# A change to a kernel

A Trainium2 kernel in Tile for eight cores. Each change is traced through the code before it is run; then its result is given, and at the end why.

## The inputs

From the reference program:

~~~python
D_MODEL = 1024
BATCH = 1
SEQ = 512
DEPTH = 2
CHUNK = 64
N_META = 16
SSM_GROUP = 16
SSM_GROUPS = D_MODEL // SSM_GROUP
SSM_STATE = 64
SSM_DT_MIN = 1e-3
SSM_DT_MAX = 1e-1
N_HEADS = 16
N_KV_HEADS = 4
HEAD_DIM = 64
Q_PER_KV = N_HEADS // N_KV_HEADS
WINDOW = 128
WINDOW_CHUNKS = WINDOW // CHUNK
QKV_DIM = (N_HEADS + 2 * N_KV_HEADS) * HEAD_DIM
D_FF = -(-8 * D_MODEL // (3 * 256)) * 256
RMS_EPS = 1e-5
NEG_INF = -1e30
kernel_name = "interleaved_s5_swa_sink_hybrid"
_drawn_inputs = setup_float32
def setup_float32(seed: int = 0) -> dict:
    key = jax.random.key(0)
    ks = jax.random.split(key, 24)
    n_ssm = (DEPTH + 1) // 2
    n_att = DEPTH // 2
    f32 = jnp.float32
    nrm = lambda k, shape, s: jax.random.normal(k, shape, f32) * s
    n_idx = jnp.arange(SSM_STATE, dtype=f32)
    return {
        "x": nrm(ks[0], (BATCH, SEQ, D_MODEL), 1.0),
        "meta_tokens": nrm(ks[1], (N_META, D_MODEL), 1.0),
        "ln_mix": 1.0 + nrm(ks[2], (DEPTH, D_MODEL), 0.02),
        "ln_ffn": 1.0 + nrm(ks[3], (DEPTH, D_MODEL), 0.02),
        "ssm_lam_re": -0.5 + nrm(ks[4], (n_ssm, SSM_GROUPS, SSM_STATE), 0.01),
        "ssm_lam_im": math.pi * n_idx[None, None, :] + nrm(ks[5], (n_ssm, SSM_GROUPS, SSM_STATE), 0.01),
        "ssm_log_dt": jax.random.uniform(ks[6], (n_ssm, SSM_GROUPS), f32,
                                         minval=math.log(SSM_DT_MIN), maxval=math.log(SSM_DT_MAX)),
        "ssm_b_re": nrm(ks[7], (n_ssm, SSM_GROUPS, SSM_STATE, SSM_GROUP), (2 * SSM_GROUP) ** -0.5),
        "ssm_b_im": nrm(ks[8], (n_ssm, SSM_GROUPS, SSM_STATE, SSM_GROUP), (2 * SSM_GROUP) ** -0.5),
        "ssm_c_re": nrm(ks[9], (n_ssm, SSM_GROUPS, SSM_GROUP, SSM_STATE), SSM_STATE ** -0.5),
        "ssm_c_im": nrm(ks[10], (n_ssm, SSM_GROUPS, SSM_GROUP, SSM_STATE), SSM_STATE ** -0.5),
        "ssm_d": nrm(ks[11], (n_ssm, D_MODEL), 1.0),
        "ssm_w_glu_a": nrm(ks[12], (n_ssm, D_MODEL, D_MODEL), D_MODEL ** -0.5),
        "ssm_w_glu_b": nrm(ks[13], (n_ssm, D_MODEL, D_MODEL), D_MODEL ** -0.5),
        "attn_w_qkv": nrm(ks[14], (n_att, D_MODEL, QKV_DIM), D_MODEL ** -0.5),
        "attn_b_qkv": nrm(ks[15], (n_att, QKV_DIM), 0.02),
        "attn_sinks": nrm(ks[16], (n_att, N_HEADS), 0.5),
        "attn_w_o": nrm(ks[17], (n_att, N_HEADS * HEAD_DIM, D_MODEL), (N_HEADS * HEAD_DIM) ** -0.5),
        "attn_b_o": nrm(ks[18], (n_att, D_MODEL), 0.02),
        "ffn_w_gate": nrm(ks[19], (DEPTH, D_MODEL, D_FF), D_MODEL ** -0.5),
        "ffn_w_up": nrm(ks[20], (DEPTH, D_MODEL, D_FF), D_MODEL ** -0.5),
        "ffn_w_down": nrm(ks[21], (DEPTH, D_FF, D_MODEL), D_FF ** -0.5),
        "ln_f": 1.0 + nrm(ks[22], (D_MODEL,), 0.02),
    }
def setup_float32(seed=0):
    import zlib
    import numpy as np
    out = dict(_drawn_inputs(seed))
    spreads = {}
    factors = {'ln_mix': 5.061,
     'ln_ffn': 2.93,
     'ssm_lam_re': 64.0,
     'attn_b_qkv': 2.863,
     'attn_sinks': 64.0,
     'attn_b_o': 19.821,
     'ln_f': 7.964}
    for name, (base, spread) in spreads.items():
        noise = np.random.default_rng([zlib.crc32(name.encode()), seed]).standard_normal(out[name].shape)
        drawn = base * np.exp(spread * noise) if base else spread * noise
        out[name] = __import__('jax').numpy.asarray(drawn.astype(out[name].dtype))
    for name, factor in factors.items():
        out[name] = (out[name] * factor).astype(out[name].dtype)
    return out
def setup_inputs():
    return {k: jnp.asarray(v).astype(jnp.bfloat16) for k, v in setup_float32(0).items()}
~~~

## The kernel

This version passes the check below. Parts that the changes do not touch are left out, as marked.

~~~python
import math
import concourse.bass as bass
from concourse import mybir
ALL = ("core_a", "core_b", "hbm")
G8 = [list(range(8))]
BF = mybir.dt.bfloat16
F32 = mybir.dt.float32
HF = mybir.dt.float16
AF = mybir.ActivationFunctionType
OP = mybir.AluOpType
AX = mybir.AxisListType
D = 1024
T = 8
NCH = 66
TOK = ((0, 144), (144, 128), (272, 128), (400, 128))
DF = 352
EPS = 1e-5
MAGIC = 12582912.0
NS = 3
class Bank:
    def __init__(self, shape, dt, name):
        self.shape, self.dt, self.name, self.t = shape, dt, name, None
    def __call__(self):
        return self.t
class Eng:
    last = None
    def __init__(self, e):
        self.e = e
    def __getattr__(self, name):
        f = getattr(self.e, name)
        def call(*a, **k):
            Eng.last = f(*a, **k)
            return Eng.last
        return call
class Op:
    pass
class Sched:
    LAT = 0.13
    ENGS = ("IN", "PE", "ACT", "DVE", "POOL", "SP")
    def __init__(self, psp):
        self.psp, self.ops, self.writer, self.readers, self.m = psp, [], {}, {}, 0
    def __call__(self, eng, cost, outs, ins, fn, dma=0.0):
        op = Op()
        op.eng, op.cost, op.fn, op.dma, op.m, op.seq = eng, cost, fn, dma, self.m, len(self.ops)
        op.deps, op.users, op.banks, op.outk = set(), [], [], [getattr(k, 'name', k) for k in outs]
        for k in ins:
            if k in self.writer:
                op.deps.add(self.writer[k])
            self.readers.setdefault(k, []).append(op)
        for k in outs:
            if k in self.writer:
# ... lines 52 to 56 left out
        for d in op.deps:
            d.users.append(op)
        for k in list(outs) + list(ins):
            b = k[0] if isinstance(k, tuple) else k
            if isinstance(b, Bank) and b not in op.banks:
                op.banks.append(b)
        self.ops.append(op)
    def plan(self, prio, spare, ahead):
        left, bank, of_m = {}, {}, {}
        avail = {e: [] for e in self.ENGS}
        for op in self.ops:
            op.n, op.ready = len(op.deps), 0.0
            of_m[op.m] = of_m.get(op.m, 0) + 1
            for b in op.banks:
                left[b] = left.get(b, 0) + 1
            if op.n == 0:
                avail[op.eng].append(op)
        free_at = {i: 0.0 for i in range(8)}
        eng_free = {e: 0.0 for e in self.ENGS}
        dma_free = end = 0.0
        work = {}
        order = []
        while len(order) < len(self.ops):
            lead = min(m for m, c in of_m.items() if c)
            best = None
# ... lines 82 to 134 left out
    def emit(self):
        if PLAN:
            return self.replay()
        for op in reversed(self.ops):
            op.tail = op.cost + op.dma + max((u.tail + self.LAT for u in op.users), default=0.0)
        best = None
        for w in (0.0, 4.0, 8.0, 12.0, 16.0, 24.0, 40.0, 100.0):
            for spare in (0, 2):
                for ahead in (0.0, 0.4, 0.8):
                    r = self.plan(lambda op: w * op.m - op.tail, spare, ahead)
                    if r and (best is None or r[0] < best[0]):
                        best = r + ((w, spare, ahead),)
        end, order, bank, how = best
        end, order, bank = self.plan(lambda op: how[0] * op.m - op.tail, how[1], how[2])
        Sched.last = order
        Sched.bankmap = bank
        done, loads, pool = [], [], None
        for op in order:
            for b in op.banks:
                if b.t is None:
                    b.t = self.psp.tile(b.shape, b.dt, name=b.name, tag=f"bank{bank[b]}")
            Eng.last = None
            op.ins = op.fn()
            if op.eng != "POOL":
                op.ins = Eng.last
            if op.eng == "POOL" and op.ins is not None:
                if pool is not None:
                    self.hold(op.ins, pool)
                pool = op.ins
            if op.eng == "SP":
                gate = [d for d in done if d.end <= op.start]
                if gate:
                    self.hold(op.ins, max(gate, key=lambda d: d.end).ins)
                if op.dma > 0.1:
                    if len(loads) >= 3:
                        self.hold(op.ins, loads[-3])
                    loads.append(op.ins)
            elif op.eng in ("PE", "ACT", "DVE") and op.ins is not None:
                done.append(op)
    def replay(self):
# ... lines 175 to 182 left out
        for op in Sched.last:
            for b in op.banks:
                if b.t is None:
                    b.t = self.psp.tile(b.shape, b.dt, name=b.name, tag=f"bank{banks[ids[b]]}")
# ... lines 187 to 201 left out
PLAN = None
# ... lines 203 to 225 left out
PARTS = ((0, 34), (34, 32))
def bc(ap, axis, n):
    ap = ap.unsqueeze(axis)
    shape = list(ap.shape)
    shape[axis] = n
    return ap.to_broadcast(shape)
def kernel(tc, ins, outs):
    nc = tc.nc
    from contextlib import ExitStack
    with ExitStack() as st:
        sb = st.enter_context(tc.sbuf_pool(name="sb", bufs=1))
        ps = st.enter_context(tc.psum_pool(name="ps", bufs=1))
        build(tc, nc, ins, outs[0], sb, ps)
def build(tc, nc, ins, out, sb, psp):
    pe, ve, ac, po, sy = (Eng(e) for e in (nc.tensor, nc.vector, nc.scalar, nc.gpsimd, nc.sync))
    def S(shape, dt, name):
        return sb.tile(shape, dt, name=name)
    def X(shape, dt, name, tag):
        return sb.tile(shape, dt, name=name, tag=tag)
    def tt(eng, o, a, b, op):
        return eng.tensor_tensor(out=o, in0=a, in1=b, op=op)
    def ts(eng, o, a, s1, s2, op0, op1=OP.bypass):
        return eng.tensor_scalar(out=o, in0=a, scalar1=s1, scalar2=s2, op0=op0, op1=op1)
    def stt(o, a, s, b, op0, op1):
        return ve.scalar_tensor_tensor(out=o, in0=a, scalar=s, in1=b, op0=op0, op1=op1)
    def act(o, i, f, **k):
        return ac.activation(out=o, in_=i, func=f, **k)
    def mm(o, l, r, start, stop):
        return pe.matmul(o, l, r, start=start, stop=stop)
# ... lines 255 to 261 left out
    AGP = "R p f -> S p R f"
# ... lines 263 to 317 left out
    JT = S([128, 128], BF, "JT")
# ... lines 319 to 333 left out
    def hold(dma, ins):
        tc.add_manual_dep(dma.ins, ins.ins.name, mybir.DependencyInfo(mybir.DependencyClass.Sync, mybir.DependencyReason.DATA),
                          reason="paces the loads between the exchanges")
    o = Sched(psp)
    o.hold = hold
    cnt = [0]
    def Bk(shape, dt, name):
        cnt[0] += 1
        return Bank(shape, dt, f"{name}_{cnt[0]}")
# ... lines 343 to 348 left out
    def mms(out, pairs, ncol, outs, ins):
        def go():
            ps_, o_ = pairs(), out()
            for i, (l, r) in enumerate(ps_):
                last = mm(o_, l, r, i == 0, i == len(ps_) - 1)
            return last
        o("PE", ncol, outs, ins, go)
    def table(name, cost=1.28):
        o("ACT", cost, ["tab"], [], lambda: ac.preload_act_table_set(name))
    for k_, t_ in (("lam", 3.0), ("ldt", 2.8), ("xs", 4.2), ("sp", 4.4), ("tab", 2.0), ("braw", 5.0), ("rows", 6.5), ("craw", 6.0)):
        o("IN", t_, [k_], [], lambda: None)
    after = []
    def load(key, dma, dst, src, cost=0.5):
        o("SP", cost, [key], list(after), lambda: sy.dma_start(out=dst, in_=src), dma=dma)
    def load_rows(key, dst, src, dma, step=4):
        for k0 in range(0, 8, step):
            load((key, k0), dma * step / 8, dst[:, k0:k0 + step, 0:src.shape[2]], src[:, k0:k0 + step])
# ... lines 366 to 369 left out
    def load_cols():
        for i, nm, l in ((0, "ln_ffn", 0), (1, "ln_mix", 1), (2, "ln_ffn", 1)):
            load(("cols", i), 0.06, cols[:, i:i + 1], col(ins[nm][l]))
        load(("cols", 3), 0.06, cols[:, 3:4], bqkv[bass.ds(pid * 128, 128)])
        for j in range(2):
            h = slice(64 * j, 64 * j + 64)
            load(("cols", 4, j), 0.06, cols[h, 4:5], bqkv[bass.ds(kvo + 1024 + 256 * j, 64)])
            load(("cols", 7, j), 0.06, cols[h, 7:8], ins["attn_sinks"][0:1, j:j + 1].to_broadcast([64, 1]))
        load(("cols", 6), 0.06, cols[:, 6:7], col(ins["attn_b_o"][0]))
    colkeys = [("cols", i) for i in (0, 1, 2, 3, 6)] + [("cols", i, j) for i in (4, 7) for j in range(2)]
    def load_gu(l):
        for i, nm in enumerate(("ffn_w_gate", "ffn_w_up")):
            load_rows(("wgu", l, i), wgu[l][:, i], kp(ins[nm][l]), 2.17)
    def load_dn(l):
        for i in range(2):
            load(("wdn", l, i), 0.8, wdn[l][:, i], ins["ffn_w_down"][l, 128 * i:128 * i + 128])
        load(("wdn", l, 2), 0.6, wdn[l][0:96, 2], ins["ffn_w_down"][l, 256:352])
    def loads0():
        after[:] = ["sp"]
        load_rows(("wglu", 1), wglu[:, 1], kp(ins["ssm_w_glu_b"][0]), 1.46)
        load_cols()
    def loads1():
        after[:] = ["ss0g"]
        load_rows(("wglu", 0), wglu[:, 0], kp(ins["ssm_w_glu_a"][0]), 1.46)
        load_gu(0)
        load_dn(0)
    def loads2():
        after[:] = [("GG", NC - 1)]
        load_rows("wq", wq[:], wqkv[:, :, bass.ds(pid * 128, 128)], 1.46)
        for j in range(2):
            load_rows(("wkv", j), wkv[:, :, j], wqkv[:, :, bass.ds(kvo + 1024 + 256 * j, 64)], 0.73)
        load_rows("wo", wo[:], kp(ins["attn_w_o"][0]), 1.46)
        load_gu(1)
        load_dn(1)
        load("lnf", 0.2, lnf[:], ins["ln_f"][:].partition_broadcast(32))
    NM = len(TOK)
    NT = [n for _, n in TOK]
    M0 = [16 if t == 0 else 0 for t, _ in TOK]
    NR = [n - z for n, z in zip(NT, M0)]
    CH = PARTS
    NC = len(CH)
    part_of = [max(i for i, (c, _) in enumerate(CH) if 8 * c <= t) for t, _ in TOK]
    TRIG = "silu_and_others"
    LNEXP = "natural_log_exp_and_others"
    GELU = "gelu_apprx_tanh_and_others"
# ... lines 415 to 426 left out
    def ltr():
        for i in range(2):
            pe.transpose(plam()[:, i], lam[:, i], wide[0:8, 0:8])
    o("PE", 0.15, [plam], ["lam"], ltr)
    o("ACT", 0.1, ["dtt"], ["ldt", "tab"], lambda: act(dtt[:], ldt[:], AF.Exp))
    o("DVE", 0.08, ["lre"], [plam], lambda: ts(ve, lre[:], plam()[:, 0], -1e-4, None, OP.min))
    o("DVE", 0.08, ["lim"], [plam], lambda: ve.tensor_copy(lim[:], plam()[:, 1]))
    o("DVE", 0.08, ["a1"], ["lre", "dtt"], lambda: tt(ve, a1[:], lre[:], dtt[:], OP.mult))
    o("DVE", 0.08, ["f1"], ["lim", "dtt"], lambda: stt(f1[:], lim[:], 1.0 / (2 * math.pi), dtt[:], OP.mult, OP.mult))
    o("DVE", 0.2, ["am"], ["a1"], lambda: tt(ve, am[:], bc(a1[:], 2, 17), bc(kt[:], 1, 8), OP.mult))
    o("ACT", 0.2, ["mag"], ["am", "tab"], lambda: act(mag[:], am[:], AF.Exp))
    o("DVE", 0.2, ["ph"], ["f1"], lambda: tt(ve, ph[:], bc(f1[:], 2, 17), bc(kt[:], 1, 8), OP.mult))
    o("DVE", 0.14, ["rr"], ["ph"], lambda: ts(ve, rr[:], ph[:], MAGIC, -MAGIC, OP.add, OP.add))
    o("DVE", 0.2, ["ph"], ["ph", "rr"], lambda: tt(ve, ph[:], ph[:], rr[:], OP.subtract))
    table(TRIG)
    o("ACT", 0.2, ["sn0"], ["ph", "tab"], lambda: act(sn0[:], ph[:], AF.Sin, scale=6.283185))
    o("DVE", 0.22, ["rr"], ["ph"], lambda: stt(rr[:], ph[:], -1.0, ph[:], OP.mult, OP.max))
    o("ACT", 0.2, ["cs0"], ["rr", "tab"], lambda: act(cs0[:], rr[:], AF.Sin, scale=-6.283185, bias=halfpi[:]))
    xT = Bk([128, 8, NCH], BF, "xT")
    xg = X([NCH, 8, T, 16], BF, "xg", "X10")
    xv = xs[:].rearrange("c t (g p) -> c g t p", g=8)
    for h in range(2):
        o("DVE", 0.21, [("xg", h)], ["xs"], lambda h=h: ve.tensor_copy(xg[:, 4 * h:4 * h + 4], xv[:, 4 * h:4 * h + 4]))
    def xtr(h):
        for g in range(4 * h, 4 * h + 4):
            pe.transpose(xT()[:, g], xg[:, g].rearrange("c t p -> c (t p)"), wide[0:NCH, 0:NCH])
    for h in range(2):
        o("PE", 0.25, [(xT, h)], [("xg", h)], lambda h=h: xtr(h))
    sq = S([128, 8, NCH], BF, "sq")
    o("ACT", cA(528), ["sq"], [(xT, 0), (xT, 1)], lambda: act(sq[:], xT()[:], AF.Square))
    pss = Bk([8, NCH], F32, "pss")
    mms(lambda: pss()[:], lambda: [(blk[:], sq[:, g]) for g in range(8)], 0.35, [pss], ["sq"])
    ss0 = S([8, NCH], F32, "ss0")
    o("ACT", 0.15, ["ss0"], [pss], lambda: ac.copy(ss0[:], pss()[:]))
    ss0g = S([64, NCH], F32, "ss0g")
    def ssx():
        with tc.collective(replica_groups=G8, shared_outs=[ss0g[:]], sems=1, stream="s0_0") as cc:
            inc = cc.remote_dma_broadcast_einops(ss0g[:], ss0[:], remote_sem=cc.sems[0], repeat="R p f -> S (R p) f")
            cc.wait_inc(cc.sems[0], inc, acquire=[ss0g[:]])
    o("POOL", 0.15, ["ss0g"], ["ss0"], ssx, dma=0.4)
    loads0()
    loads1()
    V8 = lambda name: S([128, 8], F32, name)
    den, t0, qre, qim = (V8(n_) for n_ in ("den", "t0", "qre", "qim"))
    def qs():
        tt(ve, den[:], lre[:], lre[:], OP.mult)
        tt(ve, t0[:], lim[:], lim[:], OP.mult)
        tt(ve, den[:], den[:], t0[:], OP.add)
        ve.reciprocal(den[:], den[:])
        tt(ve, qre[:], lre[:], den[:], OP.mult)
        tt(ve, qim[:], lim[:], den[:], OP.mult)
    o("DVE", 0.9, ["q"], ["lre", "lim"], qs)
    LL = S([128, 2, 8, 17], F32, "LL")
# ... lines 480 to 484 left out
    def ffun():
        qr, qi = (bc(bc(q_[:], 2, 8), 1, 2) for q_ in (qre, qim))
        tt(ve, dif[:], LL[:, :, :, 0:8], LL[:, :, :, 1:9], OP.subtract)
        tt(ve, P1[:], dif[:], qr, OP.mult)
        tt(ve, P2[:], dif[:], qi, OP.mult)
        tt(ve, Fre[:], P1[:, 0], P2[:, 1], OP.add)
        tt(ve, Fim[:], P1[:, 1], P2[:, 0], OP.subtract)
    o("DVE", 1.1, ["F"], ["q", "Lre", "Lim"], ffun)
    gain = rows[:, 0].rearrange("p (g c) -> p g c", g=8)
    BA = S([128, 8, 16], F32, "BA")
    BB = S([128, 8, 16], F32, "BB")
# ... lines 496 to 500 left out
    CA = S([128, 8, 16], F32, "CA")
    CB = S([128, 8, 16], F32, "CB")
    C16 = S([128, 8, 16], HF, "C16")
    def ctr():
        for i in range(2):
            pe.transpose(pc()[:, i], craw[:, 2 * i:2 * i + 2].rearrange("p a n -> p (a n)"), ident)
    o("PE", 0.15, [pc], ["craw"], ctr)
    o("DVE", 0.2, ["CA"], [pc], lambda: ts(ve, CA[:], pc()[:, 0].rearrange("p (g c) -> p g c", g=8), nsgn[:], None, OP.mult))
    o("DVE", 0.2, ["CB"], [pc], lambda: ts(ve, CB[:], pc()[:, 1].rearrange("p (g c) -> p g c", g=8), -1.0, None, OP.mult))
    o("ACT", 0.2, ["C16"], ["CA"], lambda: ac.copy(C16[:], CA[:]))
    dgk = S([128, 8, 16], F32, "dgk")
    def dgf():
        tt(po, dgk[:], rows[:, 0].rearrange("p (g c) -> p g c", g=8), rows[:, 1].rearrange("p (g c) -> p g c", g=8), OP.mult)
        return tt(po, dgk[:], dgk[:], bc(skm[:], 1, 8), OP.mult)
    o("POOL", 0.7, ["dgk"], ["rows"], dgf)
    W1 = X([128, 8, T, 16], HF, "W1", "X12")
    W2 = X([128, 8, T, 16], HF, "W2", "X13")
    Wst = X([128, 8, 128], HF, "Wst", "X32")
    Wsw = X([128, 8, 128], HF, "Wsw", "X33")
    pg = Bk([128, 8, 16], F32, "pgk")
    for hf in range(2):
        gs = slice(4 * hf, 4 * hf + 4)
        eng, en, cst = ((po, "POOL", cP), (ve, "DVE", cD))[hf]
        o(en, cst(512), [("W2", hf)], ["BB", "F"],
          lambda gs=gs, eng=eng: tt(eng, W2[:, gs], bc(BB[:, gs], 2, T), bc(Fim[:, gs], 3, 16), OP.mult))
        o("DVE", cD(512), [("W1", hf)], ["BA", "F"],
          lambda gs=gs: tt(ve, W1[:, gs], bc(BA[:, gs], 2, T), bc(Fre[:, gs], 3, 16), OP.mult))
        pw = Bk([128, 4, 128], F32, "pw")
        def wtr(pw=pw, hf=hf):
            for i in range(4):
                g = hf * 4 + i
                mm(pw()[:, i], W1[:, g].rearrange("n t p -> n (t p)"), ident, True, False)
                mm(pw()[:, i], W2[:, g].rearrange("n t p -> n (t p)"), ident, False, True)
        o("PE", 0.6, [pw], [("W1", hf), ("W2", hf)], wtr)
        o("ACT", cA(512), [("Wst", hf)], [pw], lambda pw=pw, gs=gs: ac.copy(Wst[:, gs], pw()[:]))
        o("DVE", cD(256), [("Wsw", hf, 0)], [pw], lambda pw=pw, gs=gs: ve.tensor_copy(Wsw[:, gs, 0:64], pw()[:, :, 64:128]))
        o("ACT", cA(256), [("Wsw", hf, 1)], [pw],
          lambda pw=pw, gs=gs: ac.mul(out=Wsw[:, gs, 64:128], in_=pw()[:, :, 0:64], mul=-1.0))
        def kfun(hf=hf):
            for i in range(4):
                g = hf * 4 + i
                mm(pg()[:, g], W1[:, g].rearrange("n t p -> n (t p)"), C16[:, g], True, False)
                mm(pg()[:, g], W2[:, g].rearrange("n t p -> n (t p)"), C16[:, g], False, True)
        o("PE", 0.2, [(pg, hf)], [("W1", hf), ("W2", hf), "C16"], kfun)
    K16 = S([128, 8, 16], HF, "K16")
    o("DVE", 0.2, ["K16"], [(pg, 0), (pg, 1), "dgk"], lambda: tt(ve, K16[:], pg()[:], dgk[:], OP.add))
    M = S([128, 8, T, 16], HF, "M")
    for hf in range(2):
        pm = Bk([128, 4, 8, 16], F32, "pm")
        def mfun(hf=hf, pm=pm):
            for i in range(4):
                t = hf * 4 + i
                mm(pm()[:, i], wide[:, 16 * (7 - t):16 * (7 - t) + 128], K16[:], True, True)
        o("PE", 0.3, [pm], ["K16"], mfun)
        tsl = slice(hf * 4, hf * 4 + 4)
        if hf:
            o("DVE", cD(512), [("M", hf)], [pm], lambda pm=pm, tsl=tsl: ve.tensor_copy(M[:, :, tsl], pm()[:].rearrange("p t g c -> p g t c")))
        else:
            o("ACT", cA(512), [("M", hf)], [pm], lambda pm=pm, tsl=tsl: ac.copy(M[:, :, tsl], pm()[:].rearrange("p t g c -> p g t c")))
    E1 = X([128, 8, T, 16], HF, "E1", "X30")
    E2 = X([128, 8, T, 16], HF, "E2", "X31")
    E = S([128, 8, T, 16], HF, "E")
    EJ = S([128, 8, T, 16], HF, "EJ")
    for hf in range(2):
        gs = slice(4 * hf, 4 * hf + 4)
        o("POOL", cP(512), [("E1", hf)], ["CA", "Lre", "F", ("W2", 0)],
          lambda gs=gs: tt(po, E1[:, gs], bc(CA[:, gs], 2, T), bc(Lre[:, gs, 9:17], 3, 16), OP.mult))
        o("DVE", cD(512), [("E2", hf)], ["CB", "Lim", "F"],
          lambda gs=gs: tt(ve, E2[:, gs], bc(CB[:, gs], 2, T), bc(Lim[:, gs, 9:17], 3, 16), OP.mult))
        o("DVE", cD2(512), [("E", hf)], [("E1", hf), ("E2", hf)], lambda gs=gs: tt(ve, E[:, gs], E1[:, gs], E2[:, gs], OP.add))
        pj = Bk([128, 512], F32, "pj")
        fl2 = lambda t_, gs=gs: t_[:, gs].rearrange("p g t c -> p (g t c)")
        mms(lambda pj=pj: pj()[:], lambda fl2=fl2: [(Jm[:], fl2(E))], cPE(512), [pj], [("E", hf)])
        o("ACT", cA(512), [("EJ", hf)], [pj], lambda pj=pj, fl2=fl2: ac.copy(fl2(EJ), pj()[:]))
    phr = X([128, 8, NCH], F32, "phr", "X11")
    rrr = X([128, 8, NCH], F32, "rrr", "X20")
    sn = X([128, 8, NCH], F32, "sn", "X22")
    cs = X([128, 8, NCH], F32, "cs", "X23")
    o("DVE", cD(528), ["phr"], ["f1"], lambda: tt(ve, phr[:], bc(f1[:], 2, NCH), bc(kr[:], 1, 8), OP.mult))
    o("DVE", cD2(528), ["rrr"], ["phr"], lambda: ts(ve, rrr[:], phr[:], MAGIC, -MAGIC, OP.add, OP.add))
    o("DVE", cD(528), ["phr"], ["phr", "rrr"], lambda: tt(ve, phr[:], phr[:], rrr[:], OP.subtract))
    o("ACT", cA(528), ["sn"], ["phr", "tab"], lambda: act(sn[:], phr[:], AF.Sin, scale=6.283185))
    o("ACT", cA(528), ["rrr"], ["phr", "tab"], lambda: act(rrr[:], phr[:], AF.Abs))
    o("ACT", cA(528), ["cs"], ["rrr", "tab"], lambda: act(cs[:], rrr[:], AF.Sin, scale=-6.283185, bias=halfpi[:]))
    WD = [n + 1 if m < NC - 1 else n for m, (_, n) in enumerate(CH)]
    rate = []
    for m in range(NC):
        r = S([128, 8, WD[m]], F32, f"rate{m}")
        po.memset(r[:, :, 0:1], 0.0)
        rate.append(r)
        o("POOL", 0.4, [("rate", m)], ["mag", ("W2", 0)],
          lambda r=r, m=m: po.tensor_copy(r[:, :, 1:WD[m]], mag[:, :, 16:17].to_broadcast([128, 8, WD[m] - 1])))
    table(LNEXP)
    prs0 = Bk([128, NCH], F32, "prs0")
    rs0 = S([128, NCH], F32, "rs0")
    u = S([128, 8, NCH], HF, "u")
    mms(lambda: prs0()[:], lambda: [(selt[:].rearrange("k t p -> k (t p)"), ss0g[:])], 0.25, [prs0], ["ss0g"])
    o("ACT", 0.15, ["rs0"], [prs0, "tab"], lambda: act(rs0[:], prs0()[:], AF.Ln, bias=epst[:]))
    o("ACT", 0.15, ["rs0"], ["rs0", "tab"], lambda: act(rs0[:], rs0[:], AF.Exp, scale=-0.5))
# ... lines 600 to 606 left out
    def ssm(m):
        o.m = m * NM // NC
        c0, n = CH[m]
        wd = WD[m]
        p1 = Bk([128, 8, wd - 1], F32, "p1")
        p2 = Bk([128, 8, wd - 1], F32, "p2")
        wk_ = [("Wst", 0), ("Wst", 1)]
        wk2_ = [("Wsw", i, j) for i in range(2) for j in range(2)]
        def pin(p, w):
            for g in range(8):
                mm(p()[:, g], w[:, g], u[:, g, c0:c0 + wd - 1], True, True)
        o("PE", 0.3, [p1], wk_ + [("u", m)], lambda: pin(p1, Wst))
        o("PE", 0.3, [p2], wk2_ + [("u", m)], lambda: pin(p2, Wsw))
        cst, snt = cs[:, :, c0:c0 + wd], sn[:, :, c0:c0 + wd]
        b = X([128, 8, wd], F32, f"b{m}", f"X2{m}" if m else "X40")
        b2 = X([128, 8, wd - 1], F32, f"b2{m}", f"X3{m}")
        s = S([128, 8, wd], F32, f"s{m}")
        w = 8 * (wd - 1)
        o("DVE", cD(w), [("b", m)], [p1, "cs"], lambda: tt(ve, b[:, :, 1:wd], p1()[:], cst[:, :, 1:wd], OP.mult))
        o("DVE", cD(w), [("b2", m)], [p2, "sn"], lambda: tt(ve, b2[:], p2()[:], snt[:, :, 1:wd], OP.mult))
        o("DVE", cD(w), [("b", m)], [("b", m), ("b2", m)], lambda: tt(ve, b[:, :, 1:wd], b[:, :, 1:wd], b2[:], OP.add))
        if m == 0:
            o("DVE", 0.08, [("b0", m)], [], lambda: ve.memset(b[:, :, 0:1], 0.0))
        else:
            pc_, sp = carry[0], carry[1]
            o("DVE", 0.08, [("b0", m)], [("s", m - 1)], lambda: ve.tensor_copy(b[:, :, 0:1], sp[:, :, pc_:pc_ + 1]))
        fl = lambda t_: t_[:].rearrange("p g c -> p (g c)")
        o("DVE", 0.1 + 0.0021 * 8 * wd, [("s", m)], [("b", m), ("b0", m), ("rate", m)],
          lambda: ve.tensor_tensor_scan(out=fl(s), data0=fl(rate[m]), data1=fl(b), initial=0.0, op0=OP.mult, op1=OP.add))
        if len(carry) < 2:
            carry.append(None)
        carry[0], carry[1] = n, s
        q1 = S([128, 8, n], HF, f"q1{m}")
# ... lines 640 to 643 left out
        for k in range(2):
            py = Bk([n, 4, T, 16], F32, "py")
            def yfun(l, r, at, py=py, k=k):
                for i in range(4):
                    g = k * 4 + i
                    last = mm(py()[:, i], l(g), r[:, g], at == 0 and i == 0, at == 2 and i == 3)
                return last
            o("PE", 0.3, [py], [("u", m), ("M", 0), ("M", 1)], lambda f=yfun: f(lambda g: u[:, g, c0:c0 + n], M, 0))
            o("PE", 0.3, [py], [("q1", m), ("E", k)], lambda f=yfun: f(lambda g: q1[:, g], E, 1))
            o("PE", 0.3, [py], [("q2", m), ("EJ", k)], lambda f=yfun: f(lambda g: q2[:, g], EJ, 2))
            o("ACT", cA(512), [("gl", m, k)], [py, "tab"],
              lambda py=py, k=k: act(gl[:, :, k * 4:k * 4 + 4].rearrange("p t g c -> p g t c"), py()[:], AF.Gelu_apprx_tanh))
        pt = Bk([128, T, n], HF, "pt")
        def gtr():
            for t in range(T):
                pe.transpose(pt()[:, t], gl[:, t], id16[0:n, 0:n])
        o("PE", 0.5, [pt], [("gl", m, 0), ("gl", m, 1)], gtr)
        gsend[m] = S([128, n, T], HF, f"gs{m}")
        o("DVE", cD(8 * n), [("gs", m)], [pt], lambda: ve.tensor_copy(gsend[m][:], pt()[:].rearrange("p t c -> p c t")))
    h0 = S([128, NCH, T], BF, "h0")
    def resid0():
        o.m = 0
        hT = Bk([128, T, NCH], BF, "hT")
        def htr():
            for t in range(T):
                pe.transpose(hT()[:, t], xs[:, t], wide[0:NCH, 0:NCH])
        o("PE", 0.5, [hT], ["xs"], htr)
        o("ACT", cA(528), ["h0"], [hT], lambda: ac.copy(h0[:], hT()[:].rearrange("p t c -> p c t")))
    nsend = [0] * NM
    def exchange(m, dst, src, pat, how, outs, ins, n):
        def go():
            nsend[m] += 1
            with tc.collective(replica_groups=G8, shared_outs=[dst()], sems=1, stream=f"s{m}_{nsend[m] % NS}") as cc:
                inc = cc.remote_dma_broadcast_einops(dst(), src(), remote_sem=cc.sems[0], **{how: pat})
                cc.wait_inc(cc.sems[0], inc, acquire=[dst()])
        o("POOL", 0.15, outs, ins, go, dma=cX(n))
    def TB(shape, dt, name, tag=None):
        t = X(shape, dt, name, tag) if tag else S(shape, dt, name)
        return t
    kT = S([128, 528], HF, "kT")
    vT = S([128, 528], HF, "vT")
    vm = S([16, 64], HF, "vm")
    sink = colf[:, 7:8]
    qb = []
    for m in range(NM):
        qb.append(S([128, NR[m] // 64, 128], HF, f"qb{m}"))
        po.memset(qb[m][:], 0.0)
    selp = S([128, 48], HF, "selp")
    po.memset(selp[:], 0.0)
    self32 = S([128, 16], F32, "self32")
    ve.tensor_reduce(out=self32[:], in_=ident.rearrange("k (r p) -> k p r", r=8), axis=AX.X, op=OP.add)
    ve.tensor_copy(selp[:, 16:32], self32[:])
    vpid = ve.partition_id()
    gt_ = [S([128, 3, NT[m]], F32, f"gt{m}") for m in range(NM)]
    th_ = [S([128, 3, NT[m]], F32, f"th{m}") for m in range(NM)]
    G = lambda m: (gt_[m], ("gt", m))
    TH = lambda m: (th_[m], ("th", m))
    h1, h2, h3, hg, sg, R_, a_ = ([None] * NM for _ in range(7))
    def sigmoid(e, ek, x, xk, n):
        o("ACT", cA(n), [ek], [xk, "tab"], lambda: act(e, x, AF.Exp, scale=-1.0))
        o("ACT", cA(n), [ek], [ek], lambda: act(e, e, AF.Ln, bias=1.0))
        o("ACT", cA(n), [ek], [ek], lambda: act(e, e, AF.Exp, scale=-1.0))
    gg_ = [None] * NC
    def send_g(m):
        n = 8 * CH[m][1]
        gg_[m] = gg = S([128, 8, n], HF, f"gg{m}")
        exchange(o.m, lambda: gg[:], lambda: gsend[m][:].rearrange("p c t -> p (c t)"), AGP, "repeat", [("GG", m)], [("gs", m)], n)
    def glu(m):
        o.m = m
# ... lines 713 to 718 left out
        for i, p in ((1, pb), (0, pa)):
            mms(lambda p=p: p()[:], lambda i=i: [(wglu[:, i, k], gg[:, k, g0:g0 + n]) for k in range(8)], 8 * cPE(n), [p], [kg] + keys8(("wglu", i)))
        th, tk = TH(m)
        gt, gk = G(m)
        th, gt = th[:, 0], gt[:, 0]
        o("DVE", cD(n), [tk], [pb], lambda: ts(ve, th[:], pb()[:], -40.0, None, OP.max))
        sigmoid(th[:], tk, th[:], tk, n)
        o("DVE", cD(n), [gk], [pa, tk], lambda: tt(ve, gt[:], pa()[:], th[:], OP.mult))
        h1[m] = X([128, n], F32, f"h1{m}", f"h13{m}")
        o("DVE", cD(n), [("h1", m)], [gk, "h0"],
          lambda: tt(ve, h1[m][:], gt[:], h0[:, t0_ // 8:(t0_ + n) // 8].rearrange("p c t -> p (c t)"), OP.add))
    def send_h(m, res, rk, lncol, key, n):
        o.m = m
        ck = "a" if key == "c" else key
        hs = X([128, n], HF, f"hs{key}{m}", f"hs{ck}{m}")
        s2 = X([128, n], BF, f"s2{key}{m}", f"s2{ck}{m}")
# ... lines 735 to 738 left out
        o("DVE", cD2(n), [("hs", key, m)], [rk, "colf"], lambda: ts(ve, hs[:], res[:], colf[:, lncol:lncol + 1], None, OP.mult))
        exchange(m, lambda: g[:], lambda: hs[:], AGP, "repeat", [(f"X{xt}", m)], [("hs", key, m)], n)
        o("ACT", cA(n), [("s2", key, m)], [rk], lambda: act(s2[:], res[:], AF.Square))
        pr = Bk([1, n], F32, "pr")
        mms(lambda: pr()[:], lambda: [(onec[:], s2[:])], cPE(n), [pr], [("s2", key, m)])
        o("ACT", cA(n), [("ss", key, m)], [pr], lambda: ac.copy(ss[:], pr()[:]))
        exchange(m, lambda: q[:], lambda: ss[:], "R p f -> S (R p) f", "repeat", [("sg", m)], [("ss", key, m)], 1)
        prs = Bk([128, n], F32, "prs")
        R = X([128, n], F32, f"R{key}{m}", f"R{ck}{m}")
# ... lines 748 to 751 left out
        o("ACT", cA(n), [kR], [kR], lambda: act(R[:], R[:], AF.Exp, scale=-0.5))
        return (f"X{xt}", m)
    def up(m, l, hk, n):
        o.m = m
        a = a_[m] = TB([128, 3, n], HF, f"act{l}{m}", f"act{m}")
        g = hg[m]
        R, kR = R_[m]
        pg_ = Bk([128, 3, n], F32, "pgate")
        pu_ = Bk([128, 3, n], F32, "pup")
        for i, p in ((0, pg_), (1, pu_)):
            for f in range(3):
                mms(lambda p=p, f=f: p()[:, f],
                    lambda i=i, f=f: [(wgu[l][:, i, k, f * 128:f * 128 + 128], g[:, k]) for k in range(8)],
                    8 * cPE(n), [(p, f)], [hk] + keys8(("wgu", l, i)))
        gt, gk = G(m)
        th, tk = TH(m)
        gv, tv = gt[:, :, 0:n], th[:, :, 0:n]
        gf, uf = [(pg_, f) for f in range(3)], [(pu_, f) for f in range(3)]
        o("DVE", cD(3 * n), [gk], gf + [kR], lambda: tt(ve, gv, pg_()[:], bc(R[:], 1, 3), OP.mult))
        o("DVE", cD2(3 * n), [gk], [gk], lambda: ts(ve, gv, gv, -40.0, None, OP.max))
        sigmoid(tv, tk, gv, gk, 3 * n)
        o("DVE", cD(3 * n), [gk], [gk, tk], lambda: tt(ve, gv, gv, tv, OP.mult))
        o("DVE", cD(3 * n), [("act", m)], [gk] + uf, lambda: tt(ve, a[:], gv, pu_()[:], OP.mult))
# ... lines 775 to 790 left out
                o("DVE", cD(nr_ * n), [("X2", m, i)], ks, lambda o_=o_, pd=pd: ve.tensor_copy(o_, pd()[:]))
# ... lines 792 to 797 left out
        R, kR = R_[m]
# ... lines 799 to 815 left out
        R, kR = R_[m]
# ... lines 817 to 846 left out
        def vt():
            for i, c in enumerate(cs_):
                if c == 0:
                    pe.transpose(pvw()[0:64, 0], vT[64:128, 16:80], idv)
                else:
                    pe.transpose(pvw()[:, i], vT[64:128, 16 + 64 * (c - 1):16 + 64 * (c + 1)], idv)
            if m == 0:
                pe.transpose(pvw()[0:16, 4], vT[64:128, 0:16], idv)
        near = sorted({chunk_m[max(c - 1, 0)] for c in cs_} | {m})
        o("PE", 0.4, [pvw], [("vT", i) for i in near], vt)
        def vcopy():
            if m == 0:
                ve.tensor_copy(vw[0:64, 0], pvw()[0:64, 0])
                ve.tensor_copy(vw[:, 1:nc_], pvw()[:, 1:nc_])
                ve.tensor_copy(vm[:], pvw()[0:16, 4])
            else:
                ve.tensor_copy(vw[:], pvw()[:, 0:nc_])
# ... lines 864 to 879 left out
            def scores(sc=sc, cc_=cc_, pr_=pr_):
                for i, c in enumerate(cc_):
                    lq = qb[m][:, 2 * pr_ + i]
                    if c < 2:
                        w_ = 80 if c == 0 else 144
                        mm(sc()[:, i, 0:w_], lq, kT[:, 0:w_], True, True)
                    else:
                        mm(sc()[:, i, 0:16], lq, kT[:, 0:16], True, True)
                        mm(sc()[:, i, 16:144], lq, kT[:, 16 + 64 * (c - 1):16 + 64 * (c + 1)], True, True)
            near = sorted({chunk_m[max(c - 1, 0)] for c in cc_} | {0})
            o("PE", 0.3, [sc], [("qb", m, 0), ("qb", m, 1)] + [("kT", i, j) for i in near for j in range(2)], scores)
            def rowmax(sc=sc, nk=nk, mx=mx, nm=nm):
                if nk[0] < 144:
                    ve.tensor_reduce(out=mx[:, 0:1], in_=sc()[:, 0, 0:80], axis=AX.X, op=OP.max)
                    ve.tensor_reduce(out=mx[:, 1:2], in_=sc()[:, 1], axis=AX.X, op=OP.max)
                else:
                    ve.tensor_reduce(out=mx[:], in_=sc()[:], axis=AX.X, op=OP.max)
                ts(ve, mx[:], mx[:], 0.125, sink, OP.mult, OP.max)
                ts(ve, nm[:], mx[:], -1.0, None, OP.mult)
            o("DVE", 0.8, [("nm", tg)], [sc], rowmax)
            def expo(sc=sc, nk=nk, nm=nm, p_=p_, l_=l_, es=es):
                for i in range(2):
                    act(p_[:, i, 0:nk[i]], sc()[:, i, 0:nk[i]], AF.Exp, scale=0.125, bias=nm[:, i:i + 1],
                        accum_out=l_[:, i:i + 1])
                act(es[:], nm[:], AF.Exp, bias=sink)
            o("ACT", 1.0, [("p", tg), ("l", tg)], [("nm", tg), sc], expo)
            def norm(p_=p_, l_=l_, es=es, nk=nk):
                tt(ve, l_[:], l_[:], es[:], OP.add)
                ve.reciprocal(l_[:], l_[:])
                for i in range(2):
                    ts(ve, p_[:, i, 0:nk[i]], p_[:, i, 0:nk[i]], l_[:, i:i + 1], None, OP.mult)
            o("DVE", 0.75, [("p", tg)], [("p", tg), ("l", tg)], norm)
            ptw = Bk([128, 4, 128], HF, "ptw")
            def ptrans(p_=p_, ptw=ptw, nk=nk):
                for i in range(2):
                    pe.transpose(ptw()[0:nk[i] - 16, i], p_[:, i, 16:nk[i]], id16[:])
                    pe.transpose(ptw()[0:16, 2 + i], p_[:, i, 0:16], id16[:])
            o("PE", 0.35, [ptw], [("p", tg)], ptrans)
            def pcopy(pT=pT, ptw=ptw, nk=nk):
                if nk[0] < 144:
                    ac.copy(pT[0:64, 0], ptw()[0:64, 0])
                    ac.copy(pT[:, 1], ptw()[:, 1])
                else:
                    ac.copy(pT[:], ptw()[:, 0:2])
            o("ACT", cA(256), [("pT", tg)], [ptw], pcopy)
            o("DVE", cD(256), [("pTm", tg)], [ptw], lambda pTm=pTm, ptw=ptw: ve.tensor_copy(pTm[:], ptw()[0:16, 2:4]))
            def pv(pT=pT, pTm=pTm, nk=nk, pr_=pr_):
                for i in range(2):
                    w_ = nk[i] - 16
                    o_ = po_()[:, 2 * pr_ + i]
                    mm(o_, vw[0:w_, 2 * pr_ + i], pT[0:w_, i], True, False)
                    mm(o_, vm[:], pTm[:, i], False, True)
            o("PE", 0.35, [(po_, pr_)], [("pT", tg), ("pTm", tg), ("vw", m), "vm"], pv)
        pvs = [(po_, i) for i in range(npair)]
        o("DVE", cD(nr), [("oT", m, 0)], pvs, lambda: ve.tensor_copy(oT[0:64], po_()[:, :, 0:64]))
# ... lines 935 to 943 left out
    def tail(m):
# ... lines 945 to 950 left out
        def rtr():
            for tl in range(nt):
                pe.transpose(pt()[:, tl], hb[:, tl * 128:tl * 128 + 128], id16[:])
        o("PE", 0.1 * nt, [pt], [("hb", m)], rtr)
        resT = S([128, nt, 128], HF, f"resT{m}")
        o("DVE", cD(nr), [("resT", m)], [pt], lambda: ve.tensor_copy(resT[:], pt()[:]))
        pr = Bk([128, nt], F32, "prk")
        q = sg[m]
        def rsum():
            for tl in range(nt):
                mm(pr()[:, tl:tl + 1], q[:, tl * 128:tl * 128 + 128], one8[:, 0:1], True, True)
# ... lines 962 to 968 left out
        for tl in range(nt):
            for ch in range(2):
# ... lines 971 to 979 left out
                else:
                    o("ACT", cA(512), [("X2", m, tl, ch)], [pd, ("rt", m)],
                      lambda o_=o_, pd=pd, rc=rc: act(o_, pd()[:], AF.Copy, scale=rc))
        def addres():
            mine = part[:, :, bass.ds(vpid, 1)].rearrange("p t a b -> p t (a b)")
            tt(ve, mine, mine, resT[:], OP.add)
        pk_ = [("X2", m, tl, ch) for tl in range(nt) for ch in range(2)]
        o("DVE", cD2(nr) + 0.1, pk_, pk_ + [("resT", m)], addres)
        rcv = TB([128, nt, 1024], HF, f"frcv{m}", f"X4{m}")
        exchange(m, lambda: rcv[:].rearrange("p a b -> p (a b)"), lambda: part[:].rearrange("p a r b -> p (a r b)"),
                 "R (S p) f -> S (R p) f", "rearrange", [("X4", m)], pk_, nr)
        np_ = 16 * nt
        fs = S([np_, 4], F32, f"fs{m}")
        ob = X([np_, 2, 512], BF, f"ob{m}", f"ob{m % 2}")
        pfs = []
        for ch in range(2):
            pf = Bk([np_, 512], F32, "pf")
            pfs.append(pf)
            junk = X([np_, 512], BF, f"junk{m}{ch}", f"junk{ch}")
            mms(lambda pf=pf: pf()[:], lambda ch=ch: [(selp[:, 16 - 16 * tl:16 - 16 * tl + np_], rcv[:, tl, ch * 512:ch * 512 + 512])
                                                     for tl in range(nt)], nt * cPE(512), [pf], [("X4", m)])
            o("ACT", cA(512), [("fs", m, ch)], [pf],
              lambda ch=ch, pf=pf, junk=junk: act(junk[:], pf()[:], AF.Square, accum_out=fs[:, ch:ch + 1]))
# ... lines 1003 to 1006 left out
        for ch in range(2):
            o("DVE", cD(512), [("ob", m, ch)], [pfs[ch], ("fs", m, 3), "lnf"],
              lambda ch=ch: stt(ob[:, ch], pfs[ch]()[:], fs[:, 3:4], lnf[0:np_, ch * 512:ch * 512 + 512], OP.mult, OP.mult))
        fo = TB([128, nt, 1024], BF, f"fo{m}", f"X0{m}")
        for tl in range(nt):
            exchange(m, lambda tl=tl: fo[:, tl], lambda tl=tl: ob[16 * tl:16 * tl + 16].rearrange("p a b -> p (a b)"),
                     "R p f -> S (R p) f", "repeat", [("X0", m, tl)], [("ob", m, 0), ("ob", m, 1), ("X0", m)], nr // nt)
        def store():
            for tl in range(nt):
                t0_ = TOK[m][0] + M0[m] - 16 + 128 * tl
                (sy, ac)[tl].dma_start(out=out[0, t0_:t0_ + 128], in_=fo[:, tl])
        o("POOL", 0.01, [("out", m)], [("X0", m, tl) for tl in range(nt)], store)
    def colcopy():
        ve.tensor_copy(colf[:, 0:5], cols[:, 0:5])
        ve.tensor_copy(colf[:, 6:8], cols[:, 6:8])
# ... lines 1022 to 1026 left out
    table(LNEXP)
    hk = [None] * NM
    for m in range(NM):
        glu(m)
        hk[m] = send_h(m, h1[m], ("h1", m), 0, "a", NT[m])
    loads2()
    for m in range(NM):
        up(m, 0, hk[m], NT[m])
        down0(m)
        hk[m] = send_h(m, h2[m], ("h2", m), 1, "b", NT[m])
    for m in range(NM):
        qkv(m, hk[m])
        attn(m)
        hk[m] = send_h(m, h3[m], ("h3", m), 2, "c", NR[m])
    for m in range(NM):
        up(m, 1, hk[m], NR[m])
        tail(m)
    ET = mybir.EngineType
    with tc.manual_schedule(engines={ET.PE, ET.Activation, ET.DVE, ET.SP}):
        o.emit()
~~~

## The check

Each version is built for the chip and then run in the instruction-level simulator with its race detector on. The run must end, and the outputs must be finite and agree with the reference within bounds. A version can fail by a data race, a semaphore race, a deadlock, NaN or inf, wrong values, a read of memory that it has not written, or a refusal by the build. The simulator fills memory that was never written with NaN and refuses most reads of bytes that still belong to an earlier tile. Tile gives a tile its slot at its first write; tiles of one tag take their slots in the order in which the code first writes them, while other ready work may be reordered; a deadlock over slots is found when the kernel is built. The race detector takes semaphore waits and drains, with what follows from them, as order. Queue order serves between TensorE's matmuls and transposes, except in the row-tile case below; on another engine it does not order a compute instruction's write after an earlier compute instruction's read, whatever the distance. It also counts as data races, when nothing orders them, two engines on one PSUM bank and 32-partition quadrant, reads included; two matmuls from different row tiles of one tiling mode into one bank and quadrant; and two Pool instructions in which different Q7 cores both read or both write the same 16 partitions, the cores being counted from each operand's start partition. A wait on an engine's compute instruction covers its earlier compute instructions. Most reads of SBUF or PSUM bytes last written under another tensor's name are refused, padding included.

## Change 1, to the kernel above

~~~diff
--- before.py
+++ after.py
@@ -16,7 +16,6 @@
 DF = 352
 EPS = 1e-5
 MAGIC = 12582912.0
-NS = 3
 class Bank:
     def __init__(self, shape, dt, name):
         self.shape, self.dt, self.name, self.t = shape, dt, name, None
@@ -443,7 +442,7 @@
     o("DVE", 0.22, ["rr"], ["ph"], lambda: stt(rr[:], ph[:], -1.0, ph[:], OP.mult, OP.max))
     o("ACT", 0.2, ["cs0"], ["rr", "tab"], lambda: act(cs0[:], rr[:], AF.Sin, scale=-6.283185, bias=halfpi[:]))
     xT = Bk([128, 8, NCH], BF, "xT")
-    xg = X([NCH, 8, T, 16], BF, "xg", "X10")
+    xg = X([NCH, 8, T, 16], BF, "xg", "gt0")
     xv = xs[:].rearrange("c t (g p) -> c g t p", g=8)
     for h in range(2):
         o("DVE", 0.21, [("xg", h)], ["xs"], lambda h=h: ve.tensor_copy(xg[:, 4 * h:4 * h + 4], xv[:, 4 * h:4 * h + 4]))
@@ -459,10 +458,16 @@
     ss0 = S([8, NCH], F32, "ss0")
     o("ACT", 0.15, ["ss0"], [pss], lambda: ac.copy(ss0[:], pss()[:]))
     ss0g = S([64, NCH], F32, "ss0g")
-    def ssx():
-        with tc.collective(replica_groups=G8, shared_outs=[ss0g[:]], sems=1, stream="s0_0") as cc:
-            inc = cc.remote_dma_broadcast_einops(ss0g[:], ss0[:], remote_sem=cc.sems[0], repeat="R p f -> S (R p) f")
-            cc.wait_inc(cc.sems[0], inc, acquire=[ss0g[:]])
+    shared, room = [], []
+    def send(dst, src, **how):
+        i = len(shared)
+        shared.append(dst)
+        def go():
+            cc = room[0]
+            inc = cc.remote_dma_broadcast_einops(dst, src, remote_sem=cc.sems[i], **how)
+            cc.wait_inc(cc.sems[i], inc, acquire=[dst])
+        return go
+    ssx = send(ss0g[:], ss0[:], repeat="R p f -> S (R p) f")
     o("POOL", 0.15, ["ss0g"], ["ss0"], ssx, dma=0.4)
     loads0()
     loads1()
@@ -513,10 +518,10 @@
         tt(po, dgk[:], rows[:, 0].rearrange("p (g c) -> p g c", g=8), rows[:, 1].rearrange("p (g c) -> p g c", g=8), OP.mult)
         return tt(po, dgk[:], dgk[:], bc(skm[:], 1, 8), OP.mult)
     o("POOL", 0.7, ["dgk"], ["rows"], dgf)
-    W1 = X([128, 8, T, 16], HF, "W1", "X12")
-    W2 = X([128, 8, T, 16], HF, "W2", "X13")
-    Wst = X([128, 8, 128], HF, "Wst", "X32")
-    Wsw = X([128, 8, 128], HF, "Wsw", "X33")
+    W1 = X([128, 8, T, 16], HF, "W1", "gt2")
+    W2 = X([128, 8, T, 16], HF, "W2", "gt3")
+    Wst = X([128, 8, 128], HF, "Wst", "th2")
+    Wsw = X([128, 8, 128], HF, "Wsw", "th3")
     pg = Bk([128, 8, 16], F32, "pgk")
     for hf in range(2):
         gs = slice(4 * hf, 4 * hf + 4)
@@ -557,8 +562,8 @@
             o("DVE", cD(512), [("M", hf)], [pm], lambda pm=pm, tsl=tsl: ve.tensor_copy(M[:, :, tsl], pm()[:].rearrange("p t g c -> p g t c")))
         else:
             o("ACT", cA(512), [("M", hf)], [pm], lambda pm=pm, tsl=tsl: ac.copy(M[:, :, tsl], pm()[:].rearrange("p t g c -> p g t c")))
-    E1 = X([128, 8, T, 16], HF, "E1", "X30")
-    E2 = X([128, 8, T, 16], HF, "E2", "X31")
+    E1 = X([128, 8, T, 16], HF, "E1", "th0")
+    E2 = X([128, 8, T, 16], HF, "E2", "th1")
     E = S([128, 8, T, 16], HF, "E")
     EJ = S([128, 8, T, 16], HF, "EJ")
     for hf in range(2):
@@ -572,7 +577,7 @@
         fl2 = lambda t_, gs=gs: t_[:, gs].rearrange("p g t c -> p (g t c)")
         mms(lambda pj=pj: pj()[:], lambda fl2=fl2: [(Jm[:], fl2(E))], cPE(512), [pj], [("E", hf)])
         o("ACT", cA(512), [("EJ", hf)], [pj], lambda pj=pj, fl2=fl2: ac.copy(fl2(EJ), pj()[:]))
-    phr = X([128, 8, NCH], F32, "phr", "X11")
+    phr = X([128, 8, NCH], F32, "phr", "gt1")
     rrr = X([128, 8, NCH], F32, "rrr", "X20")
     sn = X([128, 8, NCH], F32, "sn", "X22")
     cs = X([128, 8, NCH], F32, "cs", "X23")
@@ -618,8 +623,8 @@
         o("PE", 0.3, [p1], wk_ + [("u", m)], lambda: pin(p1, Wst))
         o("PE", 0.3, [p2], wk2_ + [("u", m)], lambda: pin(p2, Wsw))
         cst, snt = cs[:, :, c0:c0 + wd], sn[:, :, c0:c0 + wd]
-        b = X([128, 8, wd], F32, f"b{m}", f"X2{m}" if m else "X40")
-        b2 = X([128, 8, wd - 1], F32, f"b2{m}", f"X3{m}")
+        b = X([128, 8, wd], F32, f"b{m}", f"Yb{m}")
+        b2 = X([128, 8, wd - 1], F32, f"b2{m}", f"Yc{m}")
         s = S([128, 8, wd], F32, f"s{m}")
         w = 8 * (wd - 1)
         o("DVE", cD(w), [("b", m)], [p1, "cs"], lambda: tt(ve, b[:, :, 1:wd], p1()[:], cst[:, :, 1:wd], OP.mult))
@@ -669,17 +674,17 @@
                 pe.transpose(hT()[:, t], xs[:, t], wide[0:NCH, 0:NCH])
         o("PE", 0.5, [hT], ["xs"], htr)
         o("ACT", cA(528), ["h0"], [hT], lambda: ac.copy(h0[:], hT()[:].rearrange("p t c -> p c t")))
-    nsend = [0] * NM
     def exchange(m, dst, src, pat, how, outs, ins, n):
-        def go():
-            nsend[m] += 1
-            with tc.collective(replica_groups=G8, shared_outs=[dst()], sems=1, stream=f"s{m}_{nsend[m] % NS}") as cc:
-                inc = cc.remote_dma_broadcast_einops(dst(), src(), remote_sem=cc.sems[0], **{how: pat})
-                cc.wait_inc(cc.sems[0], inc, acquire=[dst()])
+        go = send(dst(), src(), **{how: pat})
         o("POOL", 0.15, outs, ins, go, dma=cX(n))
+    base = {}
     def TB(shape, dt, name, tag=None):
-        t = X(shape, dt, name, tag) if tag else S(shape, dt, name)
-        return t
+        if tag is None or tag[:2] not in ("X0", "X1", "X4"):
+            return X(shape, dt, name, tag) if tag else S(shape, dt, name)
+        if tag not in base:
+            base[tag] = S([128, 8 * NT[int(tag[2:])]], HF, tag)
+        v = base[tag][:, 0:shape[1] * shape[2]]
+        return (v.bitcast(dt) if dt != HF else v).rearrange("p (a b) -> p a b", a=shape[1])
     kT = S([128, 528], HF, "kT")
     vT = S([128, 528], HF, "vT")
     vm = S([16, 64], HF, "vm")
@@ -694,8 +699,8 @@
     ve.tensor_reduce(out=self32[:], in_=ident.rearrange("k (r p) -> k p r", r=8), axis=AX.X, op=OP.add)
     ve.tensor_copy(selp[:, 16:32], self32[:])
     vpid = ve.partition_id()
-    gt_ = [S([128, 3, NT[m]], F32, f"gt{m}") for m in range(NM)]
-    th_ = [S([128, 3, NT[m]], F32, f"th{m}") for m in range(NM)]
+    gt_ = [X([128, 3, NT[m]], F32, f"gt{m}", f"gt{m}") for m in range(NM)]
+    th_ = [X([128, 3, NT[m]], F32, f"th{m}", f"th{m}") for m in range(NM)]
     G = lambda m: (gt_[m], ("gt", m))
     TH = lambda m: (th_[m], ("th", m))
     h1, h2, h3, hg, sg, R_, a_ = ([None] * NM for _ in range(7))
@@ -1042,5 +1047,7 @@
         up(m, 1, hk[m], NR[m])
         tail(m)
     ET = mybir.EngineType
-    with tc.manual_schedule(engines={ET.PE, ET.Activation, ET.DVE, ET.SP}):
-        o.emit()
+    with tc.collective(replica_groups=G8, shared_outs=shared, sems=len(shared)) as cc:
+        room.append(cc)
+        with tc.manual_schedule(engines={ET.PE, ET.Activation, ET.DVE, ET.SP}):
+            o.emit()
~~~

### Trace

1. The hunks, in order.
- `NS` goes, with its last use, `stream=f"s{m}_{nsend[m] % NS}"`.
- `xg` moves from tag X10 to gt0.
- `ssx` becomes `send(...)`. It appends to `shared` and uses `cc.sems[i]` of one common collective, `room[0]`.
- W1, W2, Wst, Wsw move to gt2, gt3, th2, th3. E1, E2 move to th0, th1, and phr to gt1.
- `b`, `b2` move to new tags Yb{m}, Yc{m}.
- `exchange` calls `dst()` and `src()` while recording.
- `TB` turns tags X0, X1, X4 into views of one untagged base tile per m.
- `gt_`, `th_` become tagged tiles.
- One `tc.collective` encloses `manual_schedule` and `emit`.

2. Is a name now evaluated too early? `send(dst(), src(), ...)` runs at record time. In send_g, `gg` is set on the line before, and `gsend[m]` is set in ssm, whose op writes the key `("gs", m)` that send_g reads. In send_h, `hs` is allocated before its exchange, and the `g`, `q`, `ss` lines are left out. In tail, `rcv` and `ob` precede their exchanges, and `fo` is made just before its loop. `shared` is complete before `with tc.collective(... shared_outs=shared ...)`, and `room.append(cc)` runs before `o.emit()` calls any `go`. Nothing printed is read before it exists.

3. Semaphore count. ssx gives index 0 and send_g gives two more. send_h gives 2 x 3 stages x 4 blocks = 24. Tail has NR = 128 for every m (144-16, 128, 128, 128), so nt = 1: one X4 and one X0 exchange each, 8 in all. That prints 35; down0 and attn are partly left out and probably add about 8. The Trainium skill's overview gives 256 hardware semaphores per core, of which some are reserved; this likely fits. Each `cc.sems[i]` serves one exchange and one `wait_inc`, so no later increment can meet an earlier wait. That is stricter than the old reuse, and a semaphore race is closed.

4. Shapes of the TB views. The base is `[128, 8 * NT]` fp16: 1152 elements for m=0 and 1024 otherwise. A gathered g of `[128, 8, 144]` takes 1152; for layer 1, m=0 it takes 8 x 128 = 1024. `rcv` `[128,1,1024]` takes 1024. `fo` is bf16, and `bitcast` between 2-byte types keeps the count. `.rearrange("p (a b) -> p a b", a=shape[1])` divides in all of these. Later uses such as `g[:, k]`, `rcv[:, tl, ...]` and `fo[:, tl]` index a view legally. All bytes carry the base's single name, so no read meets bytes under another name. "act{m}" starts with "ac" and takes the old path.

5. Slots: does a gt or th tile start while the older tile of its tag is still needed, or in the wrong order? Sched holds no direct key for it, so chains must.
- gt0: xg feeds xT, then sq, ss0, ssx, rs0, u, and so GG 0 before glu(0) writes gt0.
- th0, th1: E1 and E2 are consumed by both E halves. Part 0 loops k=0,1 and needs `("E", k)`, so gl 0 and GG 0 follow.
- gt1: phr is read for sn and rrr. Both sn and cs precede b of part 0, hence GG 0. Token blocks 0 and 1 lie in part 0 (tokens below 272), so glu(1) comes after.
- gt2, gt3: W1, W2 feed Wst, Wsw and K16, all needed before any GG.
- th2, th3: Wst, Wsw are read by `pin` for part 0 and also part 1. Blocks 2 and 3 start at 272 and 400, which are part 1, so glu(2) and glu(3) need GG 1, after both reads.

Every new tile starts after the last reader of the old one by true data flow, so no slot cycle arises.

6. Could the single collective demand two tiles of one bufs=1 tag at once? All entries of `shared` belong to it from its start. X0, X1, X4 are now single base tiles, which answers the known repeats. gg and ss0g are untagged `S` tiles. Early users of X3 (E1, E2, Wst, Wsw, b2) were moved away, and early users of X1 and X4 too, so no scratch tile competes with a receive buffer. X2 keeps rrr, sn, cs, but in tail the X2 keys are sent partials, not destinations. The allocation of `q` in send_h and the receives in down0 and attn are left out and cannot be judged.

7. Cross-core reuse is the real risk: per-exchange entry is gone, so nothing at entry delays a peer's write into a buffer still being read. Take fo into X0 at core B, sent by core A. A's send needs ob, hence pf, hence `("X4", m)`. That wait includes B's partials. B's X4 send needs B's `act`, which needs every gate and up matmul of `up(m, 1)`, and earlier uses of X0 come before those. So B's reads precede its send, A's wait and A's write.

8. X4 in the tail: A's partials depend on the later gathers from B, which derive from B's h2 and h3. If X4 also served down0, B's read of it produced h2, which fed B's "b" send, so it is ordered. X1: if "c" reuses the buffer of "b", A's h3 needs all heads, so it needs B's attention output. That needs `("qb", m, ...)`, the kT keys near m (for chunk pair 2m, 2m+1 the index c-1 = 2m includes m) and `("vT", i)` with m. B's reads for qkv(m) are thus finished. The combining exchange in attn is not printed, but a head-sharded output with `attn_w_o` requires one.

9. Sources: hs of "a" and "c" share a tag. Between them every peer has received "a", waited on its semaphore, and answered with later exchanges that this core waits on. The overwrite by "c" follows the delivered data. The DMA rule that only a full completion count means landed data is kept by `wait_inc(..., inc, ...)`.

10. Pool order: `go` returns None as the old one did, so the hold chain for POOL is unchanged. Sends keep the emitted order on all cores, since the plan is the same program everywhere, and each wait stands behind its own send. No crossing wait appears.

11. Space: Yb and Yc add 1120+1088+1024+992 = 4224 bytes at most. The gt/th growth is 320 (gt0), 576 (gt1), 512 each for gt2, gt3, th1, th2, th3, and 320 for th0, about 3.8 KB. X3 and X1 scratch shrinks or stays. The total cannot be formed from the printed lines.

12. Weighing: no certain fault is found. The riskiest new access is the remote write of `fo` into base X0 without its own entry. It is closed by the `[("X4", m)]` input of the pf matmuls, which carries each peer's progress. What remains is unseen tags of `q`, and how the builder takes overlapping entries in one collective. The forecast is a pass; the likeliest failure is a slot deadlock over such a tag.

Verdict before the run: it passes the check (chance of passing: 70 in 100).

### Result

The version passed the check.

## Why change 1 passed

A near version deadlocked:

~~~text
concourse.bass_interp.DeadlockException: Deadlock detected!
Tile hgc0_359 (needed by I-458, InstRemoteDMABroadcastHostgenTriggerAnt from kernel.py::1045) is waiting for a slot of tag 'X10' of pool 'sb' (bufs=1); all of that tag's slots are held by hga0_273.
Tile hgc1_376 (needed by I-458, InstRemoteDMABroadcastHostgenTriggerAnt from kernel.py::1045) is waiting for a slot of tag 'X11' of pool 'sb' (bufs=1); all of that tag's slots are held by hga1_280.
Tile hgc2_393 (needed by I-458, InstRemoteDMABroadcastHostgenTriggerAnt from kernel.py::1045) is waiting for a slot of tag 'X12' of pool 'sb' (bufs=1); all of that tag's slots are held by hga2_287.
[cut]
~~~

From that version to this one:

~~~diff
--- before.py
+++ after.py
@@ -678,7 +678,12 @@
         go = send(dst(), src(), **{how: pat})
         o("POOL", 0.15, outs, ins, go, dma=cX(n))
+    base = {}
     def TB(shape, dt, name, tag=None):
-        t = X(shape, dt, name, tag) if tag else S(shape, dt, name)
-        return t
+        if tag is None or tag[:2] not in ("X0", "X1", "X4"):
+            return X(shape, dt, name, tag) if tag else S(shape, dt, name)
+        if tag not in base:
+            base[tag] = S([128, 8 * NT[int(tag[2:])]], HF, tag)
+        v = base[tag][:, 0:shape[1] * shape[2]]
+        return (v.bitcast(dt) if dt != HF else v).rearrange("p (a b) -> p a b", a=shape[1])
     kT = S([128, 528], HF, "kT")
     vT = S([128, 528], HF, "vT")
~~~

The easiest place to break was `shared_outs=shared`. One `tc.collective` now spans every exchange, so all receive buffers are needed together. Two of them could not both be tiles of one tag in pool `sb`, which has `bufs=1`.

The near version's message shows this rule. The broadcast trigger I-458 needs hgc0_359 while tag X10's slot is held by hga0_273; X11 and X12 wait likewise for hga1_280 and hga2_287. There `TB` made each a fresh tile by `X(shape, dt, name, tag)`. The old slot can be released only after its last reader, and that reader comes after sends inside the same collective, so the build found a cycle (likely by that path; the message names holder and waiter only).

The passing `TB` makes one tile per tag, `base[tag] = S(...)`, and returns views of it. No second tile then asks for a slot. The base holds 8 * 144 = 1152 fp16 elements for m=0 and 1024 otherwise, enough for the printed users `rcv` and `fo` (1024 each).

Scratch tiles were also moved off the receive tags: `xg`, `phr`, `W1`, `W2` from X1m, `E1`, `E2`, `Wst`, `Wsw`, `b2` from X3m and `b` of part 0 from X40. Reuse of a base across cores is ordered by data, for example `fo` behind `("X4", m)`, whose count covers every peer. Each exchange has its own `cc.sems[i]`.

On a chip. No chip run of this version is shown, and a pass in the simulator leaves that open.

The trace in hindsight. The forecast was right. Step 6 decided it: all of `shared` is held from the start of the collective, and X0, X1 and X4 are single base tiles. Recounted: 1 + 2 + 24 + 8 = 35 printed sends, Yb and Yc 4224 bytes, gt and th growth 3776 bytes.

Guesses or left-out lines carried step 3 ("probably add about 8"), step 7 on earlier users of X0, and step 8 on down0, attn and "if "c" reuses the buffer of "b"". The message pairs hgc with hga on X1. The pass settles for this version step 12's doubts about a slot deadlock and about overlapping views in `shared`, and the space total that step 11 left open.

To carry over. When many exchanges are merged into one collective, check that no two different tiles in `shared_outs`, and no scratch tile needed while one of them is held, need the same slot of a bufs=1 tag; then check that reuse of a merged buffer is ordered across cores by data.
